# A change to a kernel

A Trainium2 kernel in raw Bass. Each change is traced through the code before it is run; then its result is given, and at the end why.

## The inputs

From the reference program:

~~~python
D_MODEL = 1024
BATCH = 1
SEQ = 512
DEPTH = 2
CHUNK = 64
N_A_LAYERS = DEPTH // 2
N_B_LAYERS = DEPTH - N_A_LAYERS
A_HEADS = 8
A_KEY_DIM = 128
A_VAL_DIM = D_MODEL // A_HEADS
A_FORGET_DIM = A_HEADS * A_KEY_DIM
A_IN_DIM = 2 * A_FORGET_DIM + 2 * D_MODEL
B_HEADS = 16
B_HEAD_DIM = D_MODEL // B_HEADS
B_DIM = B_HEADS * B_HEAD_DIM
B_PAST_CHUNKS = 8
B_BAND = (B_PAST_CHUNKS + 1) * CHUNK
REL_CLIP = 256
N_REL = REL_CLIP + CHUNK
FFN_DIM = -(-8 * D_MODEL // (3 * 256)) * 256
NORM_EPS = 1e-6
N_MOD = 6
MASK_VALUE = -1e30
MIN_FORGET = 1e-30
DEPTH_2 = 1
D_INNER = D_MODEL
M_WIDTH = D_INNER // 2
M_HEADS = 4
M_HEAD_DIM = M_WIDTH // M_HEADS
H_WIDTH = D_INNER - M_WIDTH
H_GROUPS = 8
HYENA_ORDER = 2
N_DIR = 2
CHUNK_2 = 128
FILTER_EMB = 33
FILTER_HIDDEN = 64
N_SIN = 3
DECAY_TARGET = 1e-2
FAST_DECAY_PCT = 0.3
SLOW_DECAY_PCT = 1.5
D_FF = 4 * D_MODEL
N_GATE = 2 * N_DIR * M_HEADS
EPS = 1e-6
OFF_MQ = 0
OFF_MK = OFF_MQ + M_WIDTH
OFF_HV = OFF_MK + M_WIDTH
def setup_inputs(seed=0):
    out = dict(first_inputs(seed))
    for name, value in second_inputs(seed + 1).items():
        if name != "x":
            out[name + "_2"] = value
    return out
def setup_inputs(seed=0):
    import zlib
    import numpy as np
    out = dict(_drawn_inputs(seed))
    spreads = {}
    factors = {'norm_mix': 6.774,
     'norm_ffn': 4.657,
     'a_out_norm': 7.838,
     'kv_norm': 8.0,
     'b_rel_bias': 2.927}
    for name, (base, spread) in spreads.items():
        noise = np.random.default_rng([zlib.crc32(name.encode()), seed]).standard_normal(out[name].shape)
        drawn = base * np.exp(spread * noise) if base else spread * noise
        out[name] = __import__('jax').numpy.asarray(drawn.astype(out[name].dtype))
    for name, factor in factors.items():
        out[name] = (out[name] * factor).astype(out[name].dtype)
    return out
~~~

## The kernel

This version passes the check below. Parts that the changes do not touch are left out, as marked.

~~~python
import itertools
import math
from contextlib import ExitStack
import concourse.bass as bass
from concourse import mybir
F32 = mybir.dt.float32
F32R = mybir.dt.float32r
I8 = mybir.dt.int8
ALU = mybir.AluOpType
ACT = mybir.ActivationFunctionType
AX = mybir.AxisListType
P = 128
SEQ = 512
D = 1024
# ... lines 15 to 17 left out
A_HEADS = 8
# ... lines 19 to 23 left out
M_HEADS = 4
HW = 512
D_FF = 4 * D
FH = 64
# ... lines 28 to 55 left out
def plan_stream():
# ... lines 57 to 61 left out
    def one(label, i, mods=0):
# ... lines 63 to 77 left out
                put("fi", 2 * g)
                put("fi", 2 * g + 1)
            if g:
                put("fo", g - 1)
    ffn("0")
    w("kk", 4, 1)
    for x in ("vv", "qq", "wo1"):
        w(x, 4)
    ffn("1")
    w("mgate", 1)
    w("mqk", 4)
    w("mv", 2)
    w("mo", 2)
    w("h2", 6)
    w("dft", 5)
    w("wo2", 4)
    for g in range(MLP_G + 1):
        if g < MLP_G:
            one("mi", g)
        if g:
            one("mout", g - 1)
    return s
# ... lines 100 to 105 stand in the diff
def plan_heads():
    at = {}
    for h in range(A_HEADS):
        first, gap = HEAD_START[h], HEAD_START[h + 1] - HEAD_START[h]
        for i in range(PAIR_STEPS + 1):
            at.setdefault(first + i * gap // (PAIR_STEPS + 1), []).append(("pair", h, i) if i < PAIR_STEPS else ("out", h, 0))
        out = first + PAIR_STEPS * gap // (PAIR_STEPS + 1)
        for later, kind in ((2, "columns"), (3, "diagonal"), (4, "spread"), (6, "result")):
            at.setdefault(out + later, []).append((kind, h, 0))
    return at
A_EVENTS = plan_heads()
A_PLACES = HOOKS * len(A_SLOTS)
A_LATE = [e for x in sorted(A_EVENTS) if x >= A_PLACES for e in A_EVENTS[x]]
def events_at(idx, hook):
    return A_EVENTS.get(idx * HOOKS + hook, [])
STREAM = plan_stream()
W_AT, W_LIST, M_BEFORE = {}, [], []
for _s in STREAM:
    if _s[0] == "W":
        W_AT[_s[1:]] = len(W_LIST)
        W_LIST.append(_s[1:])
    else:
# ... lines 128 to 150 left out
def plan_outputs():
    first, ready, frees, used = {}, [], [], {}
    places, before, last = [], [], {}
# ... lines 154 to 202 left out
    out("wo1", 8, "dve", slots=[("wo1", i) for i in range(4)], banks=(0, 1, 2, 3))
# ... lines 204 to 242 left out
def build(nc, A, stop=None):
    hi_ring, raw_ring = 2, 3
    ctx = ExitStack()
    with ctx:
# ... lines 247 to 250 left out
        bank = [ctx.enter_context(nc.psum_tensor(f"bank{i}", [P, SEQ], F32)) for i in range(8)]
# ... lines 252 to 265 left out
        onec = sb("onec", [P, 1])
        ident = sb("ident", [P, P])
# ... lines 268 to 274 left out
        scr = sb("scr", [P, 8, SEQ])
        sq = [scr[:, 0, :], scr[:, 1, :]]
        tn = [scr[:, 2 + x, :] for x in range(4)]
        uf = [scr[:, 4, :], scr[:, 5, :]]
        ssum = scr[:, 6, :]
        diag = scr[:, 7, :].rearrange("p (a b) -> p a b", a=TB)
        ssum2 = scr[:, 5, :]
        diag2 = scr[:, 4, :].rearrange("p (a b) -> p a b", a=TB)
# ... lines 283 to 308 left out
        tap_dif = [scr[:, 2 + t, :] for t in range(TB)]
        f_row = f_z[0:1, :]
        m_row = scr[0:1, 7, :]
        f_pair = scr[:, 7, 0:P]
# ... lines 313 to 323 left out
        zf = scr[:, 2, :]
# ... lines 325 to 332 left out
        b_v = view(ar(TB * D), TB, D)
        b_short = [view(ar(768), 768) for _ in range(4)]
        b_long = [macc[:, :, :].rearrange("p a b -> p (a b)")[:, x * SEQ:(x + 1) * SEQ] for x in range(3)] + [ar(SEQ)]
        b_off = [0, 128, 384]
        b_pt = view(scr[:, 0:4, :].rearrange("p a b -> p (a b)"), 2, 2, SEQ)
        b_T = scr[:, 4:8, :]
        b_mx = ar(16)
        b_sm = ar(16)
        b_rc = ar(16)
        ar = Arena()
        m_qk = view(ar(8 * SEQ), 8, SEQ)
        m_h = m_qk[:, 0:M_HEADS, :]
        m_v = view(ar(TB * HW), TB, HW)
        m_og = view(ar(M_HEADS * SEQ), M_HEADS, SEQ)
        m_w = view(ar(4 * 1280), 4, 1280)
        m_tri = view(ar(2 * P), 2, P)
        m_sel = view(ar(M_HEADS * P), M_HEADS, P)
        cv = view(ar(2 * SEQ), 2, SEQ)
        m_cc = ar(32)
        m_em = ar(32)
        m_rd = ar(16)
        m_dd = ar(16)
# ... lines 355 to 363 stand in the diff
        m_dg = [scr[:, x, :].rearrange("p (a b) -> p a b", a=TB) for x in (2, 3, 6, 7)]
        m_off = [[0, 512, 896, 1152], [0, 128, 384, 768]]
        ar = Arena(M_HEADS * SEQ)
        h_tok = [view(ar(TB * HW), TB, HW) for _ in range(3)]
        h_A = view(ar(TB * HW), TB, HW)
        h_kA = view(ar(2 * HW), 2, HW)
        h_kB = view(ar(2 * HW), 2, HW)
        h_r = ar(32)
        h_m = ar(32)
        h_t = scr[:, 0:6, :]
        spec_dram = nc.dram_tensor("spectra", (2, 2, TB, P, HW), F32).ap()
        raw_in = [sem(f"raw_in{i}") for i in range(raw_ring)]
        hi_done, lo_done = sem("hi_done"), sem("lo_done")
        m_hooked, m_pooled, m_step = sem("m_hooked"), sem("m_pooled"), sem("m_step")
        mod_sum, mod_col, acol_done = sem("mod_sum"), sem("mod_col"), sem("acol_done")
        product = sem("product")
        free = {"act": sem("out_free_act"), "dve": sem("out_free_dve")}
        gfree = {"act": sem("gram_free_act"), "dve": sem("gram_free_dve")}
        gram_ready = sem("gram_ready")
        vec_in, filt_in, x_in, mask_in, rel_in0, rel_in1, m_in = (
            sem(x) for x in ("vec_in", "filt_in", "x_in", "mask_in", "rel_in0", "rel_in1", "m_in"))
        rel_in = [rel_in0, rel_in1]
# ... lines 386 to 406 left out
        mg_q, mg_e, mg_l, mg_rows, mg_tr, mg_cc, mg_em = (
            sem(x) for x in ("mg_q", "mg_e", "mg_l", "mg_rows", "mg_tr", "mg_cc", "mg_em"))
        ml_mb, ml_a, ml_w, ml_m, ml_s, ml_p, ml_num, ml_nev, ml_den, ml_rd, ml_bc, ml_h, ml_sq, ml_bf = (
            sem(x) for x in ("ml_mb", "ml_a", "ml_w", "ml_m", "ml_s", "ml_p", "ml_num", "ml_nev", "ml_den", "ml_rd",
# ... lines 411 to 442 left out
        def finished(name, c):
            first = {"ffn0": "wo0", "kv": f"fo0_{FFN_G - 1}", "ffn1": "wo1", "final": f"fo1_{FFN_G - 1}", "post2": "wo2",
# ... lines 445 to 463 left out
        def _(sp):
            sp.dma_start(vec[:, :], A["vec"]).then_inc(vec_in, 16)
            for x in range(2):
                sp.dma_start(f_w1[0:FE, x, :], A["filt_w1"]).then_inc(filt_in, 16)
            sp.dma_start(f_z[0:FE, :], A["filt_z"]).then_inc(filt_in, 16)
            for x in range(2):
                sp.dma_start(f_w2[0:FH, :, x, :], A["filt_w23"]).then_inc(filt_in, 16)
            sp.dma_start(ident[:, :], A["ident"]).then_inc(w4_in, 16)
            for x in range(2):
                sp.dma_start(f_w4[x * FH:(x + 1) * FH, 0:2 * HW], A["filt_w4"][:, x * 2 * HW:(x + 1) * 2 * HW]).then_inc(w4_in, 16)
            where = []
            w = m = 0
            for s, item in enumerate(RING_ITEMS):
# ... lines 477 to 486 left out
                if item[0] == "W":
                    src = A["wts"][W_SOURCE[w]]
                    where.append(("W", w))
                    w += 1
                else:
                    src = A["wts"][M_SOURCE + m]
# ... lines 493 to 495 left out
            for c in range(KC):
                sp.wait_ge(h_upd, 16 + c + 1)
                sp.dma_start(A["out"].rearrange("(c p) t -> p c t", p=P)[:, c, :], H[:, c, :]).then_inc(out_done, 16)
            sp.wait_ge(out_done, 16 * KC)
        @block.gpsimd
        def _(pl):
            links = [0]
            def link(ins):
                ins.then_inc(plink, 1)
                links[0] += 1
                pl.wait_ge(plink, links[0])
            def load_mod(m):
                i = m - M_POOLED
                pl.dma_start(m_buf[i % 3], A["wts"][M_SOURCE + m]).then_inc(mod_in[i % 3], 16)
# ... lines 510 to 528 left out
            pl.memset(onec[:, :], 1.0).then_inc(const_ready, 1)
            pl.memset(ones[:, :], 1.0).then_inc(const_ready, 1)
            pl.wait_ge(filt_in, 16 * 5)
            pl.dma_start(win, A["window"]).then_inc(taps_in, 16)
            pl.dma_start(f_bias[0:1, :], A["filt_bias"]).then_inc(taps_in, 16)
            pl.wait_ge(const_ready, 4)
            pl.wait_ge(w4_in, 16 * 3)
            pl.tensor_tensor(f_pair[:, 0:FH], ident[:, 0:FH], ident[:, FH:P], ALU.add).then_inc(f_pairs, 1)
            pl.tensor_tensor(f_pair[:, FH:P], ident[:, 0:FH], ident[:, FH:P], ALU.subtract).then_inc(f_pairs, 1)
            pl.wait_ge(taps_in, 16 * 2)
            pl.dma_start(masks, A["masks"]).then_inc(mask_in, 16)
            for o in (0, 1):
                first = FIRST[f"taps{o}"]
                if o:
                    pl.wait_ge(tap_done, 2)
                a, b = tap_sum[0][0:1, :], tap_dif[0][0:1, :]
                bias = f_bias[0:1, o * HW:(o + 1) * HW]
                pl.wait_ge(*free_of(first + 1))
                link(pl.tensor_tensor(f_row, a, b, ALU.add))
                link(pl.tensor_scalar(f_row, f_row, 0.5, None, ALU.mult))
                pl.tensor_tensor(a, f_row, bias, ALU.add).then_inc(tap_done, 1)
                pl.wait_ge(tap_done, 2 * o + 1)
                pl.tensor_tensor(b, f_row, bias, ALU.add).then_inc(tap_done, 1)
            pl.wait_ge(tap_done, 4)
            pl.wait_ge(mask_in, 16)
            pl.tensor_copy(a_mask, masks.rearrange("p (l t) -> p l t", l=NLEV)).then_inc(mask_ready, 1)
            sum_mods()
            pl.wait_ge(u_l, U_MIX1 + KC)
            for h in range(B_HEADS):
                if h >= 4:
                    pl.wait_ge(at_sc, pair_event(h - 4, TB - 1) + 1)
                pl.dma_start(b_T[:, h % 4, :], A["rel"][h]).then_inc(rel_in[h % 2], 16)
                if h % 2:
                    for g in (h - 1, h):
                        pl.wait_ge(rel_in[g % 2], 16 * (g // 2 + 1))
# ... lines 564 to 571 stand in the diff
                    c = m_off[d][i] + (0 if d == 0 else i * P)
                    w = m_w[:, 2 * (h % 2) + d, c:c + P]
                    last = pl.tensor_tensor(w, w, m_tri[:, d, :], ALU.mult)
                last.then_inc(ml_m, 1)
            mask_of(0, 0)
            mask_of(0, 1)
            mask_of(1, 0)
            for h in range(M_HEADS):
                pl.wait_ge(ml_p, 8 * (h + 1))
                if h:
                    pl.wait_ge(ml_den, h)
                for d in range(2):
                    blocks = [m_w[:, 2 * (h % 2) + d, m_off[d][i]:] for i in range(TB)]
                    total = m_sum[:, d, :]
                    if d == 0:
                        pl.tensor_copy(total[:, 0:P], blocks[0][:, 0:P])
                        link(pl.tensor_tensor(total[:, P:SEQ], blocks[0][:, P:SEQ], blocks[1][:, 0:SEQ - P], ALU.add))
                        link(pl.tensor_tensor(total[:, 2 * P:SEQ], total[:, 2 * P:SEQ], blocks[2][:, 0:2 * P], ALU.add))
                        ins = pl.tensor_tensor(total[:, 3 * P:SEQ], total[:, 3 * P:SEQ], blocks[3][:, 0:P], ALU.add)
                    else:
                        pl.tensor_copy(total[:, 3 * P:SEQ], blocks[3][:, 3 * P:SEQ])
                        link(pl.tensor_tensor(total[:, 0:3 * P], blocks[3][:, 0:3 * P], blocks[2][:, 0:3 * P], ALU.add))
                        link(pl.tensor_tensor(total[:, 0:2 * P], total[:, 0:2 * P], blocks[1][:, 0:2 * P], ALU.add))
                        ins = pl.tensor_tensor(total[:, 0:P], total[:, 0:P], blocks[0][:, 0:P], ALU.add)
                    ins.then_inc(ml_sum, 1)
# ... lines 597 to 608 left out
        def _(pe):
# ... lines 610 to 634 left out
            def mod_columns(m):
                pe.wait_ge(*summed(m))
                for j in range(2):
                    mm = pe.matmul(bank[7][:, 2 * m + j:2 * m + j + 1],
                                   macc[:, m % MRING, j * P:(j + 1) * P], onec[:, :], start=True, stop=True)
# ... lines 640 to 649 left out
            def row_columns():
                pe.wait_ge(row_out, 1)
                for m in range(M_ROWS):
                    for j in range(2):
                        c = (2 * m + j) * P
                        mm = pe.matmul(bank[7][:, 2 * m + j:2 * m + j + 1], m_row[:, c:c + P], onec[0:1, :], start=True, stop=True)
# ... lines 656 to 728 left out
            def norm_cols(n, src):
                for j in range(TB):
                    mm = pe.matmul(bank[6][:, j:j + 1], src[:, j * P:(j + 1) * P], onec[:, :], start=True, stop=True)
# ... lines 732 to 759 left out
            def taps(o, t):
                n = FIRST[f"taps{o}"] + 2 * t
                banks = [claim(n), claim(n + 1)]
                for x in range(2):
                    rows = slice(x * FH, (x + 1) * FH)
                    complete(pe.matmul(banks[x][:, :], f_h[rows, 2, t * P:(t + 1) * P], f_w4[rows, (2 + o) * HW:(3 + o) * HW],
# ... lines 766 to 919 left out
            def out_steps(i):
                w, hi, lo = weights("wo1", i)
                banks = [claim(FIRST["wo1"] + 2 * i + j) for j in range(2)]
                for k in range(KC):
                    pe.wait_ge(*o_ready(k))
                    oh, ol = (x[:, (G_O + k) % NG, :] for x in (g_hi, g_lo)) if k < 4 else (x[:, k, :] for x in (u_hi, u_lo))
                    for j in range(2):
                        c = k * 256 + j * P
                        mm = three(banks[j][:, :], hi[:, c:c + P], lo[:, c:c + P], oh, ol, k == 0, k == KC - 1)
                        if k == KC - 1:
                            complete(mm, FIRST["wo1"] + 2 * i + j, w if j else None)
# ... lines 931 to 942 left out
            def turn(h, j):
# ... lines 944 to 947 left out
                for i in range(j + 1):
                    mm = pe.transpose(bank[4 + h % 2][:, i * P:(i + 1) * P], score_tile(h, j)[:, i * P:(i + 1) * P], ident[:, :])
# ... lines 950 to 990 left out
                        weighted((TB * g + j - 1) // TB, (j - 1) % TB)
            weighted(PAIRS - 1, TB - 1)
            for step in itertools.chain(*outs):
                pass
            norm("ffn1")
            ffn("1", U_FFN1, G_FFN1)
            def two_norms(k):
                if k == 1:
                    pe.wait_ge(sq_add, 8 * (MAIN["final"] + 1))
                    pe.wait_ge(*released(NORM["ffn1"]))
                    for x, src in enumerate((ssum, ssum2)):
                        for j in range(TB):
                            mm = pe.matmul(bank[6][:, x * TB + j:x * TB + j + 1], src[:, j * P:(j + 1) * P], onec[:, :],
                                           start=True, stop=True)
                    mm.then_inc(n_col, 1)
                if k == 4:
                    pe.wait_ge(n_diag, NORM["final"] + 1)
                    pe.matmul(bank[6][:, :], ones[:, :], diag[:, :, :], start=True, stop=True)
                    pe.matmul(bank[7][:, :], ones[:, :], diag2[:, :, :], start=True, stop=True).then_inc(n_bc, 1)
            slot_std("mgate", 0, FIRST["mgate"], U_PRE2, nout=1)
            for i in range(4):
                slot_std("mqk", i, FIRST["mqk"] + 2 * i, U_PRE2, hook=two_norms if i == 1 else None)
            slot_tok("mv", 0, FIRST["mv"], U_PRE2)
            pe.wait_ge(p2_rep, 1)
            pe.wait_ge(mg_rows, 1)
            for what in range(2):
# ... lines 1017 to 1029 stand in the diff
                    bound(0, 0)
                if k == 1:
                    pe.wait_ge(*free_of(FIRST["mgate"]))
                    bound(0, 1)
                if k == 3:
                    pe.wait_ge(h_upd, KC)
                    bound(1, 0)
                if k == 5:
                    pe.wait_ge(mg_cc, 2)
                    bound(1, 1)
            slot_tok("mv", 1, FIRST["mv"], U_PRE2, hook=first_bounds)
            pe.wait_ge(free["act"], FREES[FIRST["mv"] + 3][1])
            pe.wait_ge(cv_q, 8)
            def gate_steps():
                for h in range(M_HEADS):
                    w, hi, lo = weights("mo", h // 2)
                    b = claim(FIRST["mo"] + h)
                    for k in range(KC):
                        c = k * 256 + (h % 2) * P
                        mm = three(b[:, :], hi[:, c:c + P], lo[:, c:c + P], u_hi[:, k, :], u_lo[:, k, :], k == 0, k == KC - 1)
                        if k == KC - 1:
                            complete(mm, FIRST["mo"] + h, w if h % 2 else None)
                        yield
# ... lines 1053 to 1067 left out
            for h in range(M_HEADS):
# ... lines 1069 to 1094 left out
                for d in range(2):
                    pe.wait_ge(ml_sum, 2 * h + d + 1)
                    for j in range(TB):
                        mm = pe.matmul(bank[6][:, d * TB + j:d * TB + j + 1], m_sum[:, d, j * P:(j + 1) * P], onec[:, :],
# ... lines 1099 to 1101 left out
                for d in range(2):
                    pe.wait_ge(ml_rd, 2 * h + d + 1)
                    pe.matmul(bank[6 + d][:, :], ones[:, :], gs[:, d, :], start=True, stop=True).then_inc(ml_bc, 1)
            assert next(gates, None) is None
            def turn_conv(c):
# ... lines 1107 to 1109 left out
                for j in range(TB):
                    mm = pe.transpose(bank[4 + c % 2][:, j * P:(j + 1) * P], cv[:, c % 2, j * P:(j + 1) * P], ident[:, :])
                mm.then_inc(tr_done, 1)
            for i in range(6):
                slot_std("h2", i, FIRST["h2"] + 2 * i, U_PRE2)
                if i == 0:
                    for h in range(M_HEADS):
                        pe.wait_ge(ml_sq, h + 1)
                        for j in range(TB):
                            mm = pe.matmul(bank[7][:, h * TB + j:h * TB + j + 1], m_sq[h][:, j * P:(j + 1) * P], onec[:, :],
# ... lines 1120 to 1190 left out
            def turn_hyena(c):
                if c >= 2:
                    pe.wait_ge(u_l, U_MIX2 + c - 1)
                for j in range(TB):
                    mm = pe.transpose(bank[4 + c % 2][:, j * P:(j + 1) * P], h_A[:, j, c * P:(c + 1) * P], ident[:, :])
# ... lines 1196 to 1220 left out
            for g in range(MLP_G + 1):
                if 2 <= g < MLP_G:
                    slot_std("mi", g, FIRST[f"mi{g}"], U_MLP)
                if g == MLP_SUM:
                    pe.wait_ge(sq_add, 8 * (MAIN["mlp_pre2"] + 1))
                    pe.wait_ge(*released(NORM["post2"]))
                    for j in range(TB):
                        mm = pe.matmul(bank[6][:, j:j + 1], ssum[:, j * P:(j + 1) * P], onec[:, :], start=True, stop=True)
# ... lines 1229 to 1232 left out
            for j in range(TB):
                pe.matmul(bank[6][:, j:j + 1], ident[:, :], m2[:, TB + j:TB + j + 1], start=(j == 0), stop=False,
                          skip_group_check=True)
            pe.wait_ge(sq_add, 8 * (MAIN["mlp_post2"] + 1))
            for j in range(TB):
                mm = pe.matmul(bank[6][:, j:j + 1], ssum[:, j * P:(j + 1) * P], onec[:, :], start=False, stop=(j == TB - 1),
# ... lines 1239 to 1242 left out
        def _(act):
            def scale_mod(m):
                i = m - M_POOLED
                act.wait_ge(mod_in[i % 3], 16 * (i // 3 + 1))
                for k in range(KC):
                    x = m_buf[i % 3][:, k * 256:(k + 1) * 256]
                    act.activation(x, x, ACT.Identity, bias=zcol[:, 0:1], scale=cact[:, k:k + 1]).then_inc(m_scaled, 1)
# ... lines 1250 to 1262 left out
            def ahead(label, i):
                feed(W_AT[(label, i)] + hi_ring - 1)
# ... lines 1265 to 1275 left out
            def root(n):
                act.wait_ge(n_col, n + 1)
                scale = 1.0 / P if 1 <= n <= A_HEADS else 1.0 / D
                act.activation(rt[:, 0:TB], bank[6][:, 0:TB], ACT.Sqrt, bias=zcol[:, 1:2], scale=scale).then_inc(n_root, 1)
            def upper_u(name, count, shift, reuse, between=None):
                fp = FROM_NORM[name]
                for c in range(KC):
                    act.wait_ge(u_t, fp + c + 1)
                    act.wait_ge(product, reuse(c))
                    act.activation(u_hi[:, c, :], tn[c % 4], ACT.Identity, bias=shift(c)).then_inc(u_h, 1)
                    if between and c % 2:
                        between(c // 2)
            def modulated(name, count, scale, shift, reuse, between=None):
# ... lines 1289 to 1294 left out
            act.activation(lbt[:, 1, :], lbt[:, 0, :], ACT.Exp).then_inc(lb_e, 1)
            def phase(i, x):
                n, c = 2 * i + x, x * SEQ // 2
                act.activation(f_a[:, 1, c:c + SEQ // 2], read(n)[:, 0:SEQ // 2], ACT.Identity, bias=vcol("filt_b", i),
                               scale=vcol("filt_fr", i)).then_inc(free["act"], 1)
# ... lines 1300 to 1309 left out
            for i in range(3):
                for x in range(2):
# ... lines 1312 to 1314 left out
                    if (i, x) == (1, 0):
                        act.wait_ge(taps_in, 16 * 2)
                        act.dma_start(H[:, :, :], A["x"].rearrange("(c p) t -> p c t", p=P)).then_inc(x_in, 16)
# ... lines 1318 to 1330 left out
            def spectrum(o, f):
# ... lines 1332 to 1338 left out
                if f % TB:
                    act.activation(st, b[:, :], ACT.Copy, scale=2.0 / (2 * SEQ)).then_inc(free["act"], 1)
                else:
                    act.activation(st, b[:, :], ACT.Copy, scale=2.0 / (2 * SEQ)).then_inc(spec_ev, 1)
                    half += 1
                    act.wait_ge(spec_ev, half)
                    src, scale = (b[0:1, :], 1.0 / (2 * SEQ)) if f == 0 else (spec_ny[0:1, :], 1.0)
                    act.activation(st[0:1, :], src, ACT.Copy, scale=scale).then_inc(free["act"], 1)
                act.wait_ge(free["act"], FREES[n][1])
                act.dma_start(spec_dram[o, f // TB, f % TB], st).then_inc(spec_out[e % 4], 16)
            def nyquist(o):
                n = FIRST[f"sinp{o}"]
                act.activation(spec_ny[0:1, :], read(n)[0:1, :], ACT.Copy, scale=1.0 / (2 * SEQ)).then_inc(free["act"], 1)
# ... lines 1352 to 1475 left out
            def exponentials(g, j):
                for h in (2 * g, 2 * g + 1):
                    x = score_col(h, j)
                    act.wait_ge(at_mx, pair_event(h, j) + 1)
                    act.activation(score_tile(h, j), score_tile(h, j), ACT.Exp, bias=b_mx[:, x:x + 1],
# ... lines 1481 to 1488 left out
                act.wait_ge(at_v, TB * (g + 1))
                if g < 4:
                    act.activation(g_hi[:, (G_O + g) % NG, :], bank[6 + g % 2][:, :], ACT.Copy).then_inc(g_h, 1)
                else:
                    act.wait_ge(product, used("qq", 3))
                    act.activation(u_hi[:, g, :], bank[6 + g % 2][:, :], ACT.Copy).then_inc(u_h, 1)
            ahead("qq", 0)
            queries(0)
            ahead("qq", 1)
            feeds = {(0, 2): ("qq", 2), (2, 2): ("qq", 3), (4, 2): ("wo1", 0)}
            for g in range(-2, PAIRS):
                for j in range(TB):
                    if g >= 0:
                        turned_weights(2 * g, j)
                        turned_weights(2 * g + 1, j)
                    if g >= 1 and j == 1:
                        upper_o(g - 1)
                    e = TB * (g + 2) + j - 1
                    if 0 <= e < TB * PAIRS:
                        exponentials(e // TB, e % TB)
                    if (g, j) in feeds:
                        ahead(*feeds[(g, j)])
# ... lines 1511 to 1516 stand in the diff
            root(NORM["ffn1"])
            modulated("ffn1", U_FFN1, SC2_1, SH2_1, lambda c: used("wo1", 3))
            ffn("1", U_FFN1, G_FFN1, FFN_CH)
            act.wait_ge(fg_ready, 2)
            act.wait_ge(product, used("fi1", FFN_CH - 1))
            for c in range(KC):
                act.wait_ge(*finished("final", c))
                act.activation(u_hi[:, c, :], H[:, c, :], ACT.Identity, bias=zcol[:, 0:1], scale=fg[:, 0, c:c + 1]).then_inc(u_h, 1)
            ahead("mgate", 0)
            squares("final", H, range(4))
            ahead("mqk", 0)
            squares("final", H, range(4, KC))
            root(NORM["final"])
            act.wait_ge(p2_q, 1)
            act.activation(rt[:, TB:2 * TB], rc[:, 3 * TB:4 * TB], ACT.Sqrt, bias=zcol[:, 1:2], scale=1.0 / D).then_inc(p2_rt, 1)
            ahead("mqk", 1)
            act.wait_ge(n_bc, NORM["final"] + 1)
            act.activation(R12, bank[7][:, :], ACT.Copy).then_inc(p2_rep, 1)
            def middle_tap(n, c, count):
                act.wait_ge(*free_of(n))
                act.activation(cv[:, count % 2, :], cx[:, count % 2, :], ACT.Identity, bias=vcol("conv_b", c),
                               scale=vcol("conv_w", 20 + c)).then_inc(cv_y, 1)
            def query_key(c):
                act.wait_ge(cv_d, c + 1)
                act.activation(m_qk[:, c, :], cv[:, c % 2, :], ACT.Silu).then_inc(cv_q, 1)
            for i in range(4):
                ahead("mqk", i)
                for c in (2 * i, 2 * i + 1):
                    if c >= 2:
                        act.wait_ge(cv_q, c - 1)
                    middle_tap(FIRST["mqk"] + c, c, c)
                for c in (2 * i, 2 * i + 1):
                    query_key(c)
                if i == 0:
                    act.wait_ge(*free_of(FIRST["mgate"]))
                    act.activation(g_all, g_all, ACT.Identity, bias=vcol("b_gates")).then_inc(mg_b, 1)
# ... lines 1553 to 1561 stand in the diff
                act.activation(w, w, ACT.Exp, scale=-1.0).then_inc(ml_w, 1)
            ahead("mv", 0)
            act.wait_ge(mg_tr, 1)
            act.wait_ge(mg_cc, 1)
            act.activation(m_em, bank[7][:, 32:64], ACT.Exp, scale=-1.0).then_inc(mg_cc, 1)
            ahead("mv", 1)
            weights_of(0, 0)
            weights_of(0, 1)
            weights_of(1, 0)
            for j in range(TB):
                evacuate(FIRST["mv"] + j, m_v[:, j, :], ACT.Identity, bias=zcol[:, 0:1], scale=r12[:, j:j + 1])
            ahead("mo", 0)
            weights_of(1, 1)
            for h in range(M_HEADS):
                for d in range(2):
                    act.wait_ge(ml_num, 2 * h + d + 1)
                    if h:
                        act.wait_ge(ml_h, h)
                    act.activation(scr[:, 2 + d, :], bank[4 + d][:, :], ACT.Copy).then_inc(ml_nev, 1)
                if h + 2 < M_HEADS:
                    weights_of(h + 2, 0)
                    weights_of(h + 2, 1)
                if h == 1:
                    ahead("mo", 1)
            ahead("h2", 0)
            for h in range(M_HEADS):
                act.wait_ge(*free_of(FIRST["mo"] + h))
                act.activation(m_og[:, h, :], m_og[:, h, :], ACT.Sigmoid).then_inc(og_done, 1)
# ... lines 1590 to 1596 left out
            for i in range(6):
# ... lines 1598 to 1606 left out
                if i == 0:
                    act.wait_ge(ml_col, M_HEADS)
                    act.activation(rt[:, :], bank[7][:, 0:16], ACT.Sqrt, bias=zcol[:, 1:2], scale=1.0 / P).then_inc(ml_root, 1)
# ... lines 1610 to 1651 left out
            act.activation(h_r, h_m, ACT.Sqrt, bias=zcol[:, 1:2], scale=1.0 / 64).then_inc(hy_rt, 1)
            act.wait_ge(product, used("dft", 4))
            for c in range(4):
                act.wait_ge(hy_tr, c + 1)
                act.activation(u_hi[:, 4 + c, :], bank[4 + c % 2][:, :], ACT.Identity, bias=zcol[:, 0:1],
                               scale=vcol("hyena_norm", c)).then_inc(u_h, 1)
# ... lines 1658 to 1662 left out
            for c in range(KC):
                act.wait_ge(h_upd, 8 + c + 1)
                act.wait_ge(product, used("wo2", 3))
                act.activation(u_hi[:, c, :], H[:, c, :], ACT.Identity, bias=zcol[:, 0:1],
                               scale=vcol("mlp_pre2", c)).then_inc(u_h, 1)
# ... lines 1668 to 1689 left out
            act.activation(rt[:, 0:TB], bank[6][:, 0:TB], ACT.Sqrt, bias=zcol[:, 0:1], scale=1.0 / D).then_inc(n_root, 1)
        @block.vector
        def _(dve):
            links = [0]
            def link(ins):
                ins.then_inc(vlink, 1)
                links[0] += 1
                dve.wait_ge(vlink, links[0])
# ... lines 1698 to 1711 left out
            def feed(upto):
                while fed[0] <= min(upto, NW - 1):
                    w = fed[0]
                    dve.wait_ge(hi_done, w + 1)
                    dve.tensor_tensor(w_lo[RING[w]][:, :], raw[W_STREAM[w] % raw_ring][:, :], w_hi[RING[w]][:, :].bitcast(F32),
                                      ALU.subtract).then_inc(lo_done, 1)
                    fed[0] += 1
            def ahead(label, i):
                feed(W_AT[(label, i)] + hi_ring - 1)
# ... lines 1721 to 1723 left out
            def lower_u(n, k, src):
                dve.wait_ge(u_h, n + 1)
                dve.tensor_tensor(u_lo[:, k, :], src, u_hi[:, k, :].bitcast(F32), ALU.subtract).then_inc(u_l, 1)
            def lower_g(n, src, at=None):
                at = n % NG if at is None else at
                dve.wait_ge(g_h, n + 1)
                dve.tensor_tensor(g_lo[:, at, :], src, g_hi[:, at, :].bitcast(F32), ALU.subtract).then_inc(g_l, 1)
# ... lines 1731 to 1747 left out
            def on_diagonal(dst, col):
                return dve.tensor_tensor(dst, ident[:, :].unsqueeze(1).broadcast_to((P, TB, P)),
# ... lines 1750 to 1756 left out
            def normalised(name, n, count, gain, shift=None):
# ... lines 1758 to 1760 left out
                def lower(c):
                    dve.wait_ge(u_h, count + c + 1)
                    hi = u_hi[:, c, :].bitcast(F32)
                    if shift is None:
                        ins = dve.tensor_tensor(u_lo[:, c, :], tn[c % 4], hi, ALU.subtract)
                    else:
                        ins = dve.scalar_tensor_tensor(u_lo[:, c, :], tn[c % 4], mcol(shift, c), hi, ALU.add, ALU.subtract)
                    ins.then_inc(u_l, 1)
# ... lines 1769 to 1776 left out
            def modulated(name, n, count, scale, shift):
                idx = SCALES[scale][0]
# ... lines 1779 to 1785 left out
            def sum_mod(m, k):
# ... lines 1787 to 1794 left out
                else:
                    dve.wait_ge(m_step, (KC - 1) * M_STEPPED.index(m) + k)
                    ins = dve.scalar_tensor_tensor(acc, src[:, k * 256:(k + 1) * 256], cact[:, k:k + 1], acc, ALU.mult, ALU.add)
                    ins.then_inc(m_hooked if k == KC - 1 else m_step, 1)
# ... lines 1799 to 1805 left out
            dve.tensor_tensor(lbt[:, 0, :], vcols("a_lb"), vcols("a_lb"), ALU.subtract).then_inc(lb_d, 1)
# ... lines 1807 to 1809 left out
            link(dve.tensor_tensor(lbt[:, 4, :], lbt[:, 3, :], lbt[:, 3, :], ALU.subtract))
# ... lines 1811 to 1877 left out
            def head_keys(h):
# ... lines 1879 to 1885 left out
                dve.tensor_scalar(k, zf, 1.0, noml, ALU.subtract, ALU.mult).then_inc(a_keys, 1)
# ... lines 1887 to 2016 left out
                    dve.tensor_scalar(score_tile(h, j), score_tile(h, j), b_rc[:, x:x + 1], None, ALU.mult).then_inc(at_p, 1)
            def lower_o(g):
                if g < 4:
                    lower_g(G_O + g, bank[6 + g % 2][:, :])
                else:
                    lower_u(U_O + g - 4, g, bank[6 + g % 2][:, :])
            ahead("qq", 1)
            feeds = {(0, 2): ("qq", 2), (2, 2): ("qq", 3), (4, 2): ("wo1", 0)}
            for g in range(-2, PAIRS):
                for j in range(TB):
                    if g + 2 < PAIRS:
                        scaled(g + 2, j)
                        maxima(g + 2, j)
                    e = TB * (g + 2) + j - 1
                    if 0 <= e < TB * PAIRS:
                        normalise(e // TB, e % TB)
                    if g >= 1 and j == 1:
                        lower_o(g - 1)
                    if (g, j) in feeds:
                        ahead(*feeds[(g, j)])
            lower_o(PAIRS - 1)
            for i in range(4):
# ... lines 2039 to 2044 stand in the diff
            factors(NORM["ffn1"])
            modulated("ffn1", NORM["ffn1"], U_FFN1, SC2_1, SH2_1)
            dve.tensor_tensor(fg[:, 0, :], vcols("final_norm"), vcols("pre2"), ALU.mult).then_inc(fg_ready, 1)
            dve.tensor_tensor(fg[:, 1, :], vcols("final_norm"), vcols("final_norm"), ALU.mult).then_inc(fg_ready, 1)
            def lower_final(c):
                if c == 0:
                    dve.wait_ge(fg_ready, 2)
                dve.wait_ge(u_h, U_PRE2 + c + 1)
                dve.scalar_tensor_tensor(u_lo[:, c, :], H[:, c, :], fg[:, 0, c:c + 1], u_hi[:, c, :].bitcast(F32),
                                         ALU.mult, ALU.subtract).then_inc(u_l, 1)
            def add_both(c):
                k = MAIN["final"]
                dve.wait_ge(sq_done, 8 * k + c + 1)
                if c == 0:
                    dve.wait_ge(n_col, NORM["final"])
                    dve.tensor_copy(ssum, sq[0])
                    dve.tensor_scalar(ssum2, sq[0], fg[:, 1, 0:1], None, ALU.mult).then_inc(sq_add, 1)
                else:
                    dve.wait_ge(sq_add, 8 * k + c)
                    dve.tensor_tensor(ssum, ssum, sq[c % 2], ALU.add)
                    dve.scalar_tensor_tensor(ssum2, sq[c % 2], fg[:, 1, c:c + 1], ssum2, ALU.mult, ALU.add).then_inc(sq_add, 1)
            def update_H(c):
                dve.scalar_tensor_tensor(H[:, c, :], bank[6][:, :], vcol("final_norm", c), H[:, c, :], ALU.mult,
                                         ALU.mult).then_inc(h_upd, 1)
            ffn("1", G_FFN1, FFN_CH, G2_1, "wo1", lower_final)
# ... lines 2070 to 2080 left out
            dve.wait_ge(n_bc, NORM["final"])
            on_diagonal(diag, rc[:, 0:TB])
            dve.wait_ge(p2_rt, 1)
            link(dve.reciprocal(rc[:, TB:2 * TB], rt[:, TB:2 * TB]))
            link(dve.tensor_tensor(r12[:, :], rc[:, 0:TB], rc[:, TB:2 * TB], ALU.mult))
            on_diagonal(diag2, r12[:, :]).then_inc(n_diag, 1)
            ahead("mqk", 1)
            dve.wait_ge(p2_rep, 1)
            def scaled_out(n, dst):
                dve.tensor_tensor(dst, read(n)[:, :], R12, ALU.mult).then_inc(free["dve"], 1)
            def scaled_conv(n, count):
                if count >= 2:
                    dve.wait_ge(cv_d, count - 1)
                scaled_out(n, cx[:, count % 2, :])
            def outer_taps(n, c, count):
                y, x = cv[:, count % 2, :], cx[:, count % 2, :]
                w = VEC["conv_w"][0]
                dve.wait_ge(*free_of(n))
                dve.wait_ge(cv_y, count + 1)
                link(dve.scalar_tensor_tensor(y[:, 1:SEQ], x[:, 0:SEQ - 1], vec[:, w + c:w + c + 1], y[:, 1:SEQ], ALU.mult, ALU.add))
                dve.scalar_tensor_tensor(y[:, 0:SEQ - 1], x[:, 1:SEQ], vec[:, w + 40 + c:w + 40 + c + 1], y[:, 0:SEQ - 1],
                                         ALU.mult, ALU.add).then_inc(cv_d, 1)
# ... lines 2103 to 2112 stand in the diff
                    for c in (2 * i, 2 * i + 1):
                        scaled_conv(FIRST["mqk"] + c, c)
                if i == 2:
                    ahead("mqk", 3)
                for c in (2 * i, 2 * i + 1):
                    outer_taps(FIRST["mqk"] + c, c, c)
                for c in (2 * i, 2 * i + 1):
                    update_H(c)
                if i == 2:
                    for c in (6, 7):
                        scaled_conv(FIRST["mqk"] + c, c)
# ... lines 2124 to 2132 stand in the diff
                    link(dve.scalar_tensor_tensor(r_f, r_f, 0.0, r_t, ALU.min, ALU.subtract))
                    for d in range(2):
# ... lines 2135 to 2141 stand in the diff
                    dve.tensor_tensor(r_t, r_t, r_i, ALU.add).then_inc(mg_rows, 1)
            ahead("mv", 0)
            dve.wait_ge(mg_tr, 1)
            dve.tensor_copy(m_cc, bank[7][:, 0:32]).then_inc(mg_cc, 1)
            em = m_em.rearrange("p (x h) -> p x h", h=M_HEADS)
            def exponents(h, d):
                dve.wait_ge(ml_mb, 2 * h + d + 1)
                if h >= 2:
                    dve.wait_ge(ml_den, h - 1)
                b = 4 + 2 * h + d if h < 2 else 0
                for i in range(TB):
                    a, z = (i * P, SEQ) if d == 0 else (0, (i + 1) * P)
                    o = m_off[d][i]
                    x = (d * TB + i) * M_HEADS + h
                    ins = dve.tensor_scalar(m_w[:, 2 * (h % 2) + d, o:o + z - a], bank[b][:, a:z], m_cc[:, x:x + 1], 0.0,
                                            ALU.subtract, ALU.max)
                ins.then_inc(ml_a, 1)
            def masked(h):
                dve.wait_ge(ml_m, 2 * h + 2)
                for i in range(TB):
                    dve.wait_ge(ml_s, 4 * h + i + 1)
                    for d in range(2):
                        a, z = (i * P, SEQ) if d == 0 else (0, (i + 1) * P)
                        w = m_w[:, 2 * (h % 2) + d, m_off[d][i]:m_off[d][i] + z - a]
                        dve.scalar_tensor_tensor(w, bank[2 + i % 2][:, a:z], P ** -0.5, w, ALU.mult, ALU.mult).then_inc(ml_p, 1)
            dve.wait_ge(mg_cc, 1)
            exponents(0, 0)
            exponents(0, 1)
# ... lines 2170 to 2175 left out
            for h in range(M_HEADS):
# ... lines 2177 to 2185 left out
                for d in range(2):
                    on_diagonal(gs[:, d, :].rearrange("p (a b) -> p a b", a=TB), m_rd[:, d * TB:(d + 1) * TB]).then_inc(ml_rd, 1)
# ... lines 2188 to 2193 left out
                dve.tensor_tensor(m_h[:, h, :], scr[:, 2, :], bank[6][:, :], ALU.mult)
                link(dve.tensor_tensor(scr[:, 3, :], scr[:, 3, :], bank[7][:, :], ALU.mult))
                dve.tensor_tensor(m_h[:, h, :], m_h[:, h, :], scr[:, 3, :], ALU.add).then_inc(ml_h, 1)
# ... lines 2197 to 2225 left out
            for o in (0, 1):
# ... lines 2227 to 2229 left out
                for f in range(4):
# ... lines 2231 to 2240 left out
                    aa, bb, ab, ba = h_t[:, 0, :], h_t[:, 1, :], scr[:, 6, :], scr[:, 7, :]
# ... lines 2242 to 2247 left out
                    dve.tensor_tensor(yc, aa, bb, ALU.subtract)
                    ins = dve.tensor_tensor(ys, ab, ba, ALU.add)
                    if f == 0:
                        link(ins)
                        dve.tensor_copy(yc[0:1, :], aa[0:1, :])
                        ins = dve.tensor_copy(ys[0:1, :], bb[0:1, :])
                    ins.then_inc(hy_y, 1)
# ... lines 2255 to 2282 left out
            for c in range(4):
                dve.wait_ge(u_h, U_MIX2 + c + 1)
                dve.scalar_tensor_tensor(u_lo[:, 4 + c, :], bank[4 + c % 2][:, :], vcol("hyena_norm", c), u_hi[:, 4 + c, :].bitcast(F32),
                                         ALU.mult, ALU.subtract).then_inc(u_l, 1)
# ... lines 2287 to 2292 left out
            def add_normalised(name, gain, before, after=None):
                dve.wait_ge(n_bc, NORM[name] + 1)
                for c in range(KC):
                    ins = dve.scalar_tensor_tensor(tn[c % 2], Facc[:, c, :], vcol(gain, c), bank[6][:, :], ALU.mult, ALU.mult)
                    if after and c:
                        after(c - 1)
                    link(ins)
# ... lines 2300 to 2303 left out
            def lower_mlp(c):
                dve.wait_ge(u_h, U_MLP + c + 1)
                dve.scalar_tensor_tensor(u_lo[:, c, :], H[:, c, :], vcol("mlp_pre2", c), u_hi[:, c, :].bitcast(F32),
                                         ALU.mult, ALU.subtract).then_inc(u_l, 1)
# ... lines 2308 to 2363 left out
def pack(inputs):
# ... lines 2365 to 2413 left out
    def rows(w, g):
        return by_rows(w[256 * g:256 * (g + 1)], 2)
    def slot(label, i):
# ... lines 2417 to 2422 left out
        if label[:2] in ("fi", "fo"):
            n = int(label[2])
            return pair(f["ffn_w_in"][n], P * i, FFN + P * i) if label[1] == "i" else rows(f["ffn_w_out"][n], i)
# ... lines 2426 to 2433 left out
        if label == "mout":
            return rows(f["w_mlp_out_2"], i)
        src = {"wo0": f["a_w_out"][0], "kk": kv[:, :D], "qq": f["b_w_q"][0], "wo1": f["b_w_o"][0], "mqk": w2, "mo": w2[:, 3072:],
# ... lines 2437 to 2460 left out
    out["ident"] = np.eye(P, dtype=f32)
# ... lines 2462 to 2471 left out
    out["sel"] = np.stack([np.repeat((np.arange(M_HEADS) == h)[:, None], P, 1) for h in range(M_HEADS)], 1).astype(f32)
    return out
def kernel(**inputs):
# ... lines 2475 to 2478 left out
    arrays, A = {}, {}
    for name, a in pack(inputs).items():
        a = np.ascontiguousarray(a)
        arrays[f"in_{name}"] = a
        A[name] = nc.dram_tensor(f"in_{name}", a.shape, mybir.dt.from_np(a.dtype), kind="ExternalInput").ap()
    A["out"] = nc.dram_tensor("out", (D, SEQ), F32, kind="ExternalOutput").ap()
    build(nc, A)
    r = run_bass_kernel_spmd(nc, [arrays], core_ids=[0])
    return np.ascontiguousarray(r.results[0]["out"].T).reshape(1, SEQ, D)
~~~

## The check

Each version is built for the chip and then run in the instruction-level simulator with its race detector on. The run must end, and the outputs must be finite and agree with the reference within bounds. A version can fail by a data race, a semaphore race, a deadlock, NaN or inf, wrong values, a read of memory that it has not written, or a refusal by the build. The simulator fills memory that was never written with NaN and refuses most reads of bytes that still belong to an earlier tile.

## Change 1, to the kernel above

~~~diff
--- before.py
+++ after.py
@@ -100,6 +100,7 @@
 A_SLOTS = [("p0", 0), ("p0", 1), ("v0", 0), ("v0", 1), ("p0", 2), ("g0", 0), ("p0", 3), ("p0", 4), ("v0", 2), ("v0", 3),
            ("p0", 5), ("p0", 6), ("g0", 1), ("p0", 7), ("g0", 2), ("g0", 3)]
 HOOKS = 8
+G_ROWS = 68
 Y_EARLY = 4
 PAIR_STEPS = 10
 HEAD_START = [16, 35, 46, 58, 70, 90, 101, 114, 125]
@@ -355,9 +356,7 @@
         g_all = m_og[:, 0, :]
         cx = view(macc[:, :, :].rearrange("p a b -> p (a b)")[:, 0:2 * SEQ], 2, SEQ)
         R12 = macc[:, :, :].rearrange("p a b -> p (a b)")[:, 2 * SEQ:3 * SEQ]
-        gi = scr[:, 0:2, :]
-        gf = scr[:, 2:4, :]
-        gt = scr[:, 4:6, :]
+        gi, gf, gt, gr = (scr[:, x, :] for x in (0, 2, 4, 6))
         gs = scr[:, 6:8, :]
         m_sum = scr[:, 4:6, :]
         m_sq = [scr[:, x, :] for x in (0, 1, 4, 5)]
@@ -564,8 +563,9 @@
                         pl.memset(b_T[0:CHUNK, g % 4, SEQ - CHUNK:SEQ], MASK_VALUE).then_inc(rel_ready, 1)
             pl.wait_ge(*finished("final", KC - 1))
             pl.dma_start(m_tri, A["tri"]).then_inc(m_in, 16)
-            pl.dma_start(m_sel[0:M_HEADS, :, :], A["sel"]).then_inc(m_in, 16)
-            pl.wait_ge(m_in, 32)
+            for d in range(2):
+                pl.dma_start(m_sel[64 * d:64 * d + M_HEADS, :, :], A["sel"]).then_inc(m_in, 16)
+            pl.wait_ge(m_in, 48)
             def mask_of(h, d):
                 pl.wait_ge(ml_w, 2 * h + d + 1)
                 for i in range(TB):
@@ -1017,13 +1017,14 @@
                 for d in range(2):
                     for j in range(TB):
                         c = (what * 8 + d * TB + j) * M_HEADS
-                        rows = (gs if what == 0 else gt)[0:M_HEADS, d, j * P:(j + 1) * P]
-                        mm = pe.transpose(bank[7][:, c:c + M_HEADS], rows, ident[0:M_HEADS, 0:M_HEADS])
+                        y = slice(64 * d, 64 * d + M_HEADS)
+                        rows = (gr if what == 0 else gt)[y, j * P:(j + 1) * P]
+                        mm = pe.transpose(bank[7][:, c:c + M_HEADS], rows, ident[y, y])
             mm.then_inc(mg_tr, 1)
-            pe.wait_ge(m_in, 32)
+            pe.wait_ge(m_in, 48)
             def bound(h, d):
                 b = 4 + 2 * h + d if h < 2 else 0
-                pe.matmul(bank[b][:, :], m_sel[0:M_HEADS, h, :], gi[0:M_HEADS, d, :], start=True, stop=True).then_inc(ml_mb, 1)
+                pe.matmul(bank[b][:, :], m_sel[64 * d:64 * d + M_HEADS, h, :], gi[64 * d:64 * d + M_HEADS, :], start=True, stop=True).then_inc(ml_mb, 1)
             def first_bounds(k):
                 if k == 0:
                     pe.wait_ge(*free_of(FIRST["mqk"] + 4))
@@ -1511,6 +1512,7 @@
                     if (g, j) in ((-1, 3), (1, 3), (3, 3)):
                         queries((g + 3) // 2)
             upper_o(PAIRS - 1)
+            ahead("wo1", 1)
             for i in range(4):
                 ahead("wo1", i)
                 squares("ffn1", H, (2 * i, 2 * i + 1))
@@ -1553,9 +1555,9 @@
                 if i == 1:
                     ahead("mqk", 3)
                     act.wait_ge(mg_q, 1)
-                    act.activation(gt[0:M_HEADS], gt[0:M_HEADS], ACT.Exp, scale=-1.0).then_inc(mg_e, 1)
+                    act.activation(gt[0:G_ROWS, :], gt[0:G_ROWS, :], ACT.Exp, scale=-1.0).then_inc(mg_e, 1)
                     act.wait_ge(mg_e, 1)
-                    act.activation(gt[0:M_HEADS], gt[0:M_HEADS], ACT.Ln, bias=onec[0:M_HEADS, 0:1]).then_inc(mg_l, 1)
+                    act.activation(gt[0:G_ROWS, :], gt[0:G_ROWS, :], ACT.Ln, bias=onec[0:G_ROWS, 0:1]).then_inc(mg_l, 1)
             def weights_of(h, d):
                 act.wait_ge(ml_a, 2 * h + d + 1)
                 w = m_w[:, 2 * (h % 2) + d, :]
@@ -2039,6 +2041,8 @@
                 ahead("wo1", i)
                 for c in (2 * i, 2 * i + 1):
                     residual("wo1", c, G1_1, free_of(FIRST[f"fo0_{FFN_G - 1}"] + c))
+                    if c == 1:
+                        ahead("wo1", 1)
                     if c:
                         add_square("ffn1", c - 1)
             add_square("ffn1", KC - 1)
@@ -2103,10 +2107,10 @@
             scaled_out(FIRST["mgate"], g_all)
             for c in (0, 1):
                 scaled_conv(FIRST["mqk"] + c, c)
-            rows = [x[0:M_HEADS] for x in (gi, gf, gt, gs)]
+            rows = [x[0:G_ROWS, :] for x in (gi, gf, gt, gr)]
             r_i, r_f, r_t, r_s = rows
             def order(ap, d):
-                return ap[:, d, :] if d == 0 else ap[:, d, ::-1]
+                return ap[0:M_HEADS, :] if d == 0 else ap[64:64 + M_HEADS, ::-1]
             for i in range(4):
                 ahead("mqk", i)
                 if i in (1, 2):
@@ -2124,9 +2128,10 @@
                 if i == 1:
                     ahead("mqk", 2)
                     dve.wait_ge(mg_b, 1)
+                    dve.tensor_copy(gf[32:64, :], g_all[32:64, :])
                     for d in range(2):
-                        dve.tensor_copy(gi[0:M_HEADS, d, :], g_all[64 * d:64 * d + M_HEADS, :])
-                        link(dve.tensor_copy(gf[0:M_HEADS, d, :], g_all[64 * d + 32:64 * d + 32 + M_HEADS, :]))
+                        ins = dve.tensor_copy(gf[64 * d:64 * d + 32, :], g_all[64 * d + 32:64 * d + 64, :])
+                    link(ins)
                     dve.scalar_tensor_tensor(r_t, r_f, -1.0, r_f, ALU.mult, ALU.max).then_inc(mg_q, 1)
                 if i == 2:
                     dve.wait_ge(mg_l, 1)
@@ -2135,7 +2140,7 @@
                         ins = dve.tensor_tensor_scan(order(r_t, d), order(r_f, d), order(r_f, d), 0.0, ALU.add, ALU.bypass)
                     link(ins)
                 if i == 3:
-                    link(dve.tensor_tensor(r_s, r_i, r_t, ALU.subtract))
+                    link(dve.tensor_tensor(r_s, g_all[0:G_ROWS, :], r_t, ALU.subtract))
                     for d in range(2):
                         ins = dve.tensor_tensor_scan(order(r_i, d), order(r_s, d), order(r_s, d), 0.0, ALU.max, ALU.max)
                     link(ins)
~~~

### Trace

1. Hunks in order.
- `G_ROWS = 68`.
- `gi, gf, gt, gr` become single `scr` rows 0, 2, 4, 6, each [128, 512]. Direction d moves from a free index to partition 64*d.
- Pool: two `sel` DMAs into `m_sel[0:4]` and `m_sel[64:68]`; the `m_in` wait goes 32 to 48.
- PE: the transposes into `bank[7]` read partitions `64*d:64*d+4` with `ident[y, y]`; `m_in` 48; `bound` reads `m_sel` and `gi` at 64*d.
- ACT: `ahead("wo1", 1)` before the wo1 loop; Exp and Ln on `gt[0:68]`.
- DVE: `ahead("wo1", 1)` at c == 1; `rows` over 68 partitions; new `order`; the `gi` copies are removed and three `gf` copies take their place; `r_s` reads `g_all[0:68]`.

2. `m_in`: `tri` gives 16 and the two `sel` DMAs 32, so 48 in total. Both waits (pool, PE) use 48, the full count, so no partial value can meet them.

3. Who writes each new operand before its first read?
- `g_all` is all 128 partitions, written by `scaled_out(FIRST["mgate"], g_all)` and biased by ACT (`mg_b`). DVE waits `mg_b, 1`.
- `gf`: `[32:64]` from `g_all[32:64]`, d=0 `[0:32]` from `g_all[32:64]`, d=1 `[64:96]` from `g_all[96:128]`. Partitions 0..95 are written, which covers 0..67. Each copy spans 32 partitions from a quadrant start and the destinations are disjoint. `link(ins)` follows the last copy. DVE's queue is in order, and the Trainium skill (VectorE: DVE Perf Modes) names a semaphore or one intervening op as removing the same-engine stale read.
- `r_t` = max(-f, f) over 68 rows, then Exp, Ln, and `min(f,0) - r_t` into `r_f`. All inputs are written. exp(-|f|) lies in (0,1], so ln(1+·) is finite.
- i == 2: the scans write `r_t` rows 0..3 and 64..67. Rows 4..63 keep the Ln values.
- i == 3: `r_s = g_all[0:68] - r_t`. Rows 0..3 and 64..67 of `g_all` are the rows the old `gi` copies took, so the values match. Both inputs start at partition 0.
- The scans write `order(r_i, d)`, which is `gi[0:4]` and `gi[64:68]` only.
- Then `dve.tensor_tensor(r_t, r_t, r_i, ALU.add)` reads `gi[0:68]`. Rows 4..63 are never written under the name `gi`.

4. Are those bytes unwritten? `gi = scr[:, 0, :]` is `sq[0]`, in one allocated tensor `scr`. `squares("final", H, ...)` fills the `sq` buffers, and `add_both` reads `sq[0]` on all 128 partitions in `dve.tensor_copy(ssum, sq[0])`. So rows 4..63 hold finite squares of H. The sum lands in `gt` rows 4..63, and the transposes read only `y`. On ordering, `add_both` waits `sq_done` on DVE earlier than this read, which places the read after those ACT writes. The next writer, `m_sq[0]`, comes after the head loop, and its lines are left out. No NaN and no unwritten read arise here.

5. Widened writes into `scr` rows 2, 4, 6. Row 4 is `diag2` and row 6 is `ssum`. PE reads `ssum` in `two_norms` k == 1 and `diag2` at k == 4, the latter ending in `n_bc`. ACT waits `n_bc` and raises `p2_rep`, and DVE executes `dve.wait_ge(p2_rep, 1)` before any gate-row write. Row 2 (`tn[0]`, `b_pt`) was last used in earlier phases on or before that chain. Later writers of rows 2 and 4 (`ml_nev` copy, `m_sum`) come behind `ml_num` and `ml_p`, downstream of `mg_rows` and `mg_tr`. `g_all` is now read at i == 3. `m_og[:, 0, :]` is next written by the DVE evacuation of "mo" (ACT waits `free_of(FIRST["mo"] + h)`), which is later than `mg_rows`.

6. The scans. For d=1, in0 and in1 both start at partition 64 and the output starts at 64, so both SBUF inputs share a quadrant. The reversed step `::-1` acts on the free dimension as before.

7. The extra `ahead("wo1", 1)`. `feed` advances the monotone `fed[0]`, so each slot is still fed once and the totals are unchanged. With `hi_ring = 2`, the call feeds through W_AT(wo1,1)+1, which is wo1 slot 2. Slot 2 reuses the ring place of slot 0, so it needs PE to finish `out_steps(0)`. That needs `upper_o(PAIRS - 1)` (ACT, issued just before) and `lower_o(PAIRS - 1)` on DVE. DVE waits only on `u_h` for that, then feeds slot 1, which was already earlier. At c == 1 DVE waits `hi_done` for slot 2, which ACT raises before `squares`. `add_square("ffn1", 0)` comes after, and ACT then reaches it, so there is no cycle in the printed lines. ACT's `feed` body and `RING` are left out.

8. PE transposes, run by hand. `c = (what*8 + d*4 + j)*4`.
- what=0, d=0: columns 0, 4, 8, 12, operands at partition 0.
- what=0, d=1: columns 16..28, operands at partition 64.
- what=1, d=0: 32..44, partition 0.
- what=1, d=1: 48..60, partition 64.

All sixteen write `bank[7]` on partitions 0..127, and only the last carries `then_inc(mg_tr, 1)`. No wait stands between them. `ident[64:68, 64:68]` is a 4×4 identity, so the arithmetic is right and the operand start partitions agree.

9. Does moving the operands change the PE tile? The Trainium skill (TensorE: Matmul & The Clock Gate) states that the tile's row position follows the partition where the operands start in SBUF, and that small-K matmuls in distinct row groups run concurrently, starting a few ns apart. With K = 4, the d=0 transposes are row tile 0 and the d=1 transposes are row tile 64. Before the change all were row tile 0.

The Trainium skill (PSUM — Partial Sum Buffer) states that different row tiles may not access one bank at the same time, that software must synchronise them, and that such writes into one bank × quadrant collide. Here (d=0, j=3) at column 12 is directly followed by (d=1, j=0) at column 16, in the same bank and all four quadrants. The same happens again at 28→32 and 44→48. In-order completion does not keep their write windows apart, and no printed line separates them.

10. `bound`. For h<2 the banks are 4, 5, 6, 7, so the two row tiles write different banks. For h ≥ 2 both directions use bank 0. The calling lines are left out, and `exponents` must consume d=0 between them. In the passing code, `taps` gives its two row halves separate banks through `claim(n)` and `claim(n + 1)`, a separation the transposes lack.

11. Weighing. Counts, first writes and the feed order close in steps 2 to 7. The stale rows of `gi` are finite and ordered. The one open fault is step 9: adjacent TensorE writes from row tiles 0 and 64 into `bank[7]` with no semaphore, present in program order on every run, just after `pe.wait_ge(mg_rows, 1)`. The forecast is a PSUM bank conflict reported as a data race. The doubt is whether the detector treats same-engine row-tile writes to disjoint columns as a conflict; if it does not, the version passes.

Verdict before the run: it fails with a data race (chance of passing: 42 in 100).

### Result

The version failed with a data race.

~~~text
PsumBankConflict: PSUM bank conflict (core 0): PE WRITE(bank7) and the earlier PE WRITE(bank7) both use PSUM bank 7, partitions 0-31, and nothing orders them: the earlier instruction is PE instruction #6338 and engine PE is only synchronized with PE instructions through #6286. PSUM collision: two Tensor Engine matmuls from different row tiles (stationary operands at SBUF partitions 0 and 64, tiling mode 32x128) write the same PSUM bank quadrant (partitions 0-127 and 0-127) without ordering. The PE array runs different row tiles of one tiling mode concurrently; on trn2 this is NRT error 1004 (PSUM_COLLISION) at 4 or more fp32 columns per matmul and silently wrong sums at 1-2 columns.
Prior Instruction I-9417 :  PE Matmult out=[dt.float32@bank7_set+12:[[512, 128], [1, 4]]] in=[dt.float32@ident_set:[[128, 4], [1, 4]], dt.float32@scr_set+3456:[[4096, 4], [1, 128]]] start_tensor_calc=True stop_tensor_calc=True is_transpose=True tile_size=(32, 128) tile_position=(0, 0) 
Current Instruction I-9418 :  PE Matmult out=[dt.float32@bank7_set+16:[[512, 128], [1, 4]]] in=[dt.float32@ident_set+8256:[[128, 4], [1, 4]], dt.float32@scr_set+265216:[[4096, 4], [1, 128]]] start_tensor_calc=True stop_tensor_calc=True is_transpose=True tile_size=(32, 128) tile_position=(64, 0) 
~~~

## Trying a fix

Step 9 found it: instructions I-9417 and I-9418 are its 12→16 pair, row tiles 0 and 64 in `bank7`, with PE synchronized only through #6286. The repair chosen here is to order every tile change in `bank7`. Running all of d=0 first leaves one change, guarded by `mg_tr`; both readers then need 2. `bound` already changes bank for h<2.

~~~diff
--- before.py
+++ after.py
@@ -1014,6 +1014,8 @@
             pe.wait_ge(p2_rep, 1)
             pe.wait_ge(mg_rows, 1)
-            for what in range(2):
-                for d in range(2):
+            for d in range(2):
+                if d:
+                    pe.wait_ge(mg_tr, 1)
+                for what in range(2):
                     for j in range(TB):
                         c = (what * 8 + d * TB + j) * M_HEADS
@@ -1021,5 +1023,5 @@
                         rows = (gr if what == 0 else gt)[y, j * P:(j + 1) * P]
                         mm = pe.transpose(bank[7][:, c:c + M_HEADS], rows, ident[y, y])
-            mm.then_inc(mg_tr, 1)
+                mm.then_inc(mg_tr, 1)
             pe.wait_ge(m_in, 48)
             def bound(h, d):
@@ -1564,5 +1566,5 @@
                 act.activation(w, w, ACT.Exp, scale=-1.0).then_inc(ml_w, 1)
             ahead("mv", 0)
-            act.wait_ge(mg_tr, 1)
+            act.wait_ge(mg_tr, 2)
             act.wait_ge(mg_cc, 1)
             act.activation(m_em, bank[7][:, 32:64], ACT.Exp, scale=-1.0).then_inc(mg_cc, 1)
@@ -2147,5 +2149,5 @@
                     dve.tensor_tensor(r_t, r_t, r_i, ALU.add).then_inc(mg_rows, 1)
             ahead("mv", 0)
-            dve.wait_ge(mg_tr, 1)
+            dve.wait_ge(mg_tr, 2)
             dve.tensor_copy(m_cc, bank[7][:, 0:32]).then_inc(mg_cc, 1)
             em = m_em.rearrange("p (x h) -> p x h", h=M_HEADS)
~~~

The eight transposes of row tile 0 complete before PE passes `mg_tr` at 1, so the eight of tile 64 cannot overlap them. ACT and DVE read `bank[7]` only at 2. Columns and values stay the same, and PE waits on an increment already issued ahead of the wait, so no cycle arises. What remains is the left-out calls of `bound` for h of 2 and 3 in bank 0, likely separated by `ml_a`, and any left-out wait on `mg_tr`. Chance of passing: 86 in 100.

The patched version passed the check.

The run confirms that the patched version passes; it was not run on a chip. The patch cures the fault and keeps every line of the new layout. "ACT and DVE read `bank[7]` only at 2" is too wide: ACT copies `bank[7]` to `R12` earlier, behind `n_bc`. Only the transposed columns wait for 2. The remark on `bound` for h of 2 and 3 guessed at left-out calls.

## Why change 1 failed

The deciding rule is in the Trainium skill (PSUM — Partial Sum Buffer): different row tiles may not write one bank at once, and software must synchronise them. Before the change all sixteen transposes had operands starting at partition 0, so they were one row tile and queue order was enough.

A chip would be harmed: the skill page reports error 1004 for such writes at 4 or more fp32 columns per matmul, and these write `M_HEADS` = 4 (not run).

The trace in hindsight. Step 9 decided it and holds, as do the columns in step 8. The result settles the doubt in step 11: the detector does report same-engine row-tile writes to disjoint columns. Steps 5 (the "mo" evacuation), 7 (ACT's `feed`, `RING`) and 10 (`bound` for h ≥ 2) rested on left-out lines; the patched version keeps those lines, and the simulator found nothing there. The stale `gi` rows 4..63 of step 4 also remain in the patched version.

To carry over. When a change moves small-K matmul or transpose operands to another SBUF start partition, list consecutive PE instructions by row tile and output bank. Two different row tiles of one tiling mode writing one bank × quadrant need a wait on completion or an explicit drain between them, or separate banks, even at disjoint columns.
